# A change to a kernel

A Trainium2 kernel in Tile. Each change is traced through the code before it is run; then its result is given, and at the end why.

## The inputs

From the reference program:

~~~python
D_MODEL = 1024
BATCH = 1
SEQ = 256
DEPTH = 2
N_MIXERS = 2
N_HEADS = 8
HEAD_DIM = D_MODEL // N_HEADS
ATTN_WIDTH = N_HEADS * HEAD_DIM
BLOCK = 256
TOPK_BLOCKS = 3
QUERY_CHUNK = 32
CONV_WIDTH = 3
D_FF = int(math.ceil((8 * D_MODEL / 3) / 256) * 256)
N_ATTN_LAYERS = (DEPTH + 1) // 2
N_CONV_LAYERS = DEPTH // 2
EPS = 1e-6
kernel_name = "hybrid_moba_shortconv_adaln"
_drawn_inputs = setup_inputs
def setup_inputs(seed: int = 0) -> dict:
    key = jax.random.key(seed)
    ks = jax.random.split(key, 16)
    f32 = jnp.float32
    nrm = lambda k, shape, s: (jax.random.normal(k, shape, f32) * s)
    return {
        "x": nrm(ks[0], (BATCH, SEQ, D_MODEL), 1.0),
        "c": nrm(ks[1], (BATCH, D_MODEL), 1.0),
        "w_ada": nrm(ks[2], (DEPTH, D_MODEL, 6 * D_MODEL), 0.5 * D_MODEL ** -0.5),
        "b_ada": nrm(ks[3], (DEPTH, 6 * D_MODEL), 0.02),
        "norm_mix": 1.0 + nrm(ks[4], (DEPTH, D_MODEL), 0.02),
        "norm_ffn": 1.0 + nrm(ks[5], (DEPTH, D_MODEL), 0.02),
        "w_qkv": nrm(ks[6], (N_ATTN_LAYERS, D_MODEL, 3 * ATTN_WIDTH), D_MODEL ** -0.5),
        "w_o": nrm(ks[7], (N_ATTN_LAYERS, ATTN_WIDTH, D_MODEL), ATTN_WIDTH ** -0.5),
        "q_gain": 1.0 + nrm(ks[8], (N_ATTN_LAYERS, HEAD_DIM), 0.02),
        "k_gain": 1.0 + nrm(ks[9], (N_ATTN_LAYERS, HEAD_DIM), 0.02),
        "w_in": nrm(ks[10], (N_CONV_LAYERS, D_MODEL, 3 * D_MODEL), D_MODEL ** -0.5),
        "conv_w": nrm(ks[11], (N_CONV_LAYERS, CONV_WIDTH, D_MODEL), CONV_WIDTH ** -0.5),
        "w_out": nrm(ks[12], (N_CONV_LAYERS, D_MODEL, D_MODEL), D_MODEL ** -0.5),
        "w_gate_up": nrm(ks[13], (DEPTH, D_MODEL, 2 * D_FF), D_MODEL ** -0.5),
        "w_down": nrm(ks[14], (DEPTH, D_FF, D_MODEL), D_FF ** -0.5),
    }
def setup_inputs(seed=0):
    import zlib
    import numpy as np
    out = dict(_drawn_inputs(seed))
    spreads = {}
    factors = {'norm_mix': 4.619, 'norm_ffn': 6.491, 'q_gain': 8.0, 'k_gain': 8.0}
    for name, (base, spread) in spreads.items():
        noise = np.random.default_rng([zlib.crc32(name.encode()), seed]).standard_normal(out[name].shape)
        drawn = base * np.exp(spread * noise) if base else spread * noise
        out[name] = __import__('jax').numpy.asarray(drawn.astype(out[name].dtype))
    for name, factor in factors.items():
        out[name] = (out[name] * factor).astype(out[name].dtype)
    return out
~~~

## The kernel

This version passes the check below.

~~~python
from contextlib import ExitStack
import concourse.bass as bass
import concourse.tile as tile
from concourse import mybir
from concourse._compat import with_exitstack
from concourse.masks import make_identity
F32 = mybir.dt.float32
F32R = mybir.dt.float32r
BF16 = mybir.dt.bfloat16
AF = mybir.ActivationFunctionType
ALU = mybir.AluOpType
AX = mybir.AxisListType
P = 128
S = 256
D = 1024
KD = D // P
H = 8
HD = 128
DEPTH = 2
D_FF = 2816
KF = D_FF // P
CW = 256
EPS = 1e-6
MASKED = -1e30
SH_M, SC_M, G_M, SH_F, SC_F, G_F = range(6)
@with_exitstack
def trunk_kernel(ctx: ExitStack, tc: tile.TileContext, x, c, w_ada, b_ada, norm_mix, norm_ffn, w_qkv, w_o,
                 q_gain, k_gain, w_in, conv_w, w_out, w_gate_up, w_down, out):
    nc = tc.nc
    const = ctx.enter_context(tc.tile_pool(name="const", bufs=1))
    wpool = ctx.enter_context(tc.tile_pool(name="wpool", bufs=1))
    act = ctx.enter_context(tc.tile_pool(name="act", bufs=1))
    tmp = ctx.enter_context(tc.tile_pool(name="tmp", bufs=2))
    psum = ctx.enter_context(tc.tile_pool(name="psum", bufs=1, space=bass.MemoryType.PSUM))
    def ps_gemm(name):
        return psum.tile([P, 2, CW], F32, tag="gemm", name=name, bufs=4)
    def ps_misc(name):
        return psum.tile([P, 512], F32, tag="misc", name=name, bufs=2)
    def ps_alt2(name):
        return psum.tile([P, 2, CW], F32, tag="alt", name=name, bufs=2)
    def ps_alt(name):
        return psum.tile([P, 512], F32, tag="alt", name=name, bufs=2)
    crow = const.tile([KD, P], F32, name="crow")
    nc.sync.dma_start(crow, c[0].rearrange("(j p) -> j p", p=P))
    ident = const.tile([P, P], F32, name="ident")
    make_identity(nc, ident)
    one = const.tile([P, 1], F32, name="one")
    nc.vector.memset(one, 1.0)
    one_b = const.tile([P, 1], BF16, name="one_b")
    nc.vector.memset(one_b, 1.0)
    inv_d = const.tile([P, 1], F32, name="inv_d")
    nc.vector.memset(inv_d, 1.0 / D)
    eps = const.tile([P, 1], F32, name="eps")
    nc.vector.memset(eps, EPS)
    causal = const.tile([P, P], F32, name="causal")
    nc.gpsimd.memset(causal, 0.0)
    nc.gpsimd.affine_select(out=causal, in_=causal, pattern=[[-1, P]], compare_op=ALU.is_ge, fill=MASKED, base=0,
                            channel_multiplier=1)
    mask_r = const.tile([P, P], F32R, name="mask_r")
    ident_r = const.tile([P, P], F32R, name="ident_r")
    def columns(rows, n, name):
        dst = const.tile([P, n], F32, name=name)
        ps = ps_misc(name + "_ps")
        nc.tensor.transpose(ps[:, :n], rows[:n], ident[:n, :n])
        nc.vector.tensor_copy(dst, ps[:, :n])
        return dst
    c_ps = ps_misc("c_ps")
    nc.tensor.transpose(c_ps[:, :KD], crow, ident[:KD, :KD])
    sc = const.tile([P, KD], F32, name="sc")
    nc.scalar.activation(sc, c_ps[:, :KD], AF.Silu)
    def load(src, nk, ncol, name):
        wf = wpool.tile([P, 8, CW], F32, tag="wf", name=name, bufs=5)
        flat = wf.rearrange("p k c -> p (k c)")[:, :nk * ncol].rearrange("p (k c) -> p k c", c=ncol)
        nc.sync.dma_start(flat, src.rearrange("(k p) c -> p k c", p=P))
        return flat
    def prep(src, nk, name):
        wf = load(src, nk, CW, "wf_" + name)
        wh = wpool.tile([P, 8, CW], F32R, tag="wh", name="wh_" + name, bufs=3)
        wl = wpool.tile([P, 8, CW], F32R, tag="wl", name="wl_" + name, bufs=3)
        split_w(wf, wh, wl, nk)
        return wh, wl
    def split_w(wf, wh, wl, nk):
        half = nk // 2
        for a, b in ((0, half), (half, nk)):
            nc.scalar.activation(wh[:, a:b], wf[:, a:b], AF.Copy)
            nc.vector.tensor_sub(wl[:, a:b], wf[:, a:b], wh[:, a:b].bitcast(F32))
    mod = const.tile([P, DEPTH * 48], F32, name="mod")
    acc_of = {}
    def ada_piece(l, part, i):
        w = load(w_ada[l, i * 256:(i + 1) * 256, part * D:(part + 1) * D], 2, D, f"wa_{l}_{part}_{i}")
        if i == 0:
            acc_of[l, part] = tmp.tile([P, D], F32, tag="acc", name=f"acc_{l}_{part}", bufs=1)
        acc = acc_of[l, part]
        for kk in range(2):
            k = 2 * i + kk
            if k == 0:
                nc.vector.tensor_scalar(acc, w[:, kk], sc[:, k:k + 1], None, op0=ALU.mult)
            else:
                nc.vector.scalar_tensor_tensor(acc, w[:, kk], sc[:, k:k + 1], acc, op0=ALU.mult, op1=ALU.add)
        if i == 3:
            ps = ps_misc(f"mod_ps_{l}_{part}")
            parts = [tmp.tile([P, D], BF16, tag=f"part{n}", name=f"part{n}_{l}_{part}", bufs=1) for n in range(3)]
            for n, p in enumerate(parts):
                if n < 2:
                    nc.scalar.activation(p, acc, AF.Copy)
                    nc.vector.tensor_sub(acc if n == 0 else parts[2], acc, p)
            for j in range(KD):
                for n, p in enumerate(parts):
                    nc.tensor.matmul(ps[:, j:j + 1], p[:, j * P:(j + 1) * P], one_b, start=n == 0, stop=n == 2)
            col = l * 48 + part * KD
            nc.vector.tensor_add(mod[:, col:col + KD], ps[:, :KD], b_cols[:, col:col + KD])
            if part in (SC_M, SC_F):
                g = v_cols[:, (0 if part == SC_M else 16) + l * KD:][:, :KD]
                nc.vector.scalar_tensor_tensor(mod[:, col:col + KD], mod[:, col:col + KD], 1.0, g,
                                               op0=ALU.add, op1=ALU.mult)
    def mcol(l, part, k):
        i = l * 48 + part * KD + k
        return mod[:, i:i + 1]
    def ada_block(part, b):
        return load(w_ada[0, :, part * D + b * CW:][:, :CW], KD, CW, f"wa0_{part}_{b}")
    first = ada_block(SC_M, 0)
    brow = const.tile([DEPTH * 48, P], F32, name="brow")
    nc.sync.dma_start(brow, b_ada.rearrange("l (j p) -> (l j) p", p=P))
    vrow = const.tile([58, P], F32, name="vrow")
    nc.sync.dma_start(vrow[0:16], norm_mix.rearrange("l (j p) -> (l j) p", p=P))
    nc.sync.dma_start(vrow[16:32], norm_ffn.rearrange("l (j p) -> (l j) p", p=P))
    nc.sync.dma_start(vrow[32:56], conv_w[0].rearrange("w (j p) -> (w j) p", p=P))
    nc.sync.dma_start(vrow[56:57], q_gain)
    nc.sync.dma_start(vrow[57:58], k_gain)
    x_flat = act.tile([P, KD * (S + 2)], F32, tag="zh", name="x_tok")
    x_tok = x_flat[:, :2 * D].rearrange("p (t d) -> p t d", d=D)
    nc.sync.dma_start(x_tok, x[0].rearrange("(t p) d -> p t d", p=P))
    nc.vector.tensor_copy(mask_r, causal)
    nc.vector.tensor_copy(ident_r, ident)
    b_cols = columns(brow, DEPTH * 48, "b_cols")
    v_cols = columns(vrow, 58, "v_cols")
    qg = const.tile([P, 1], F32, name="qg")
    nc.vector.tensor_scalar(qg, v_cols[:, 56:57], HD ** -0.5, None, op0=ALU.mult)
    kg = v_cols[:, 57:58]
    def conv_col(j, k):
        return v_cols[:, 32 + j * KD + k:][:, :1]
    chunks = []
    def add(key, src, nk=KD):
        chunks.append(("w", key, src, nk))
    def ada(l, part):
        return [("a", l, part, i) for i in range(4)]
    def mix(adas, ws, skip=0):
        done = 0
        for i, w in enumerate(ws):
            chunks.append(w)
            want = (len(adas) * max(i + 1 - skip, 0)) // (len(ws) - skip)
            chunks.extend(adas[done:want])
            done = want
    def w(key, src, nk=KD):
        return ("w", key, src, nk)
    qkv = []
    for n, t in ((1, "k"), (2, "v")):
        for j in range(4):
            qkv.append(w((t, j), w_qkv[0][:, n * D + j * CW:][:, :CW]))
    mix(ada(0, G_M) + ada(0, SC_F), qkv)
    mix(ada(0, SH_F), [w(("o", j), w_o[0][:, j * CW:][:, :CW]) for j in range(4)])
    def ffn_chunks(l):
        gu, dn = [], []
        for j in range(KF // 2):
            gu.append(w(("g", l, j), w_gate_up[l][:, j * CW:][:, :CW]))
            gu.append(w(("u", l, j), w_gate_up[l][:, D_FF + j * CW:][:, :CW]))
        for j in range(4):
            for i, (a, n) in enumerate(((0, 8), (8, 8), (16, 6))):
                dn.append(w(("d", l, j, i), w_down[l][a * P:(a + n) * P, j * CW:(j + 1) * CW], n))
        return gu, dn
    gu, dn = ffn_chunks(0)
    mix(ada(0, G_F) + ada(1, SH_M) + ada(1, SC_M), gu, 4)
    mix(ada(1, G_M), dn)
    cin = []
    for j in range(4):
        for n, t in ((1, "cg"), (2, "cu"), (0, "cb")):
            cin.append(w((t, j), w_in[0][:, n * D + j * CW:][:, :CW]))
    mix(ada(1, SC_F), cin, 4)
    mix(ada(1, SH_F), [w(("co", j), w_out[0][:, j * CW:][:, :CW]) for j in range(4)])
    gu, dn = ffn_chunks(1)
    mix(ada(1, G_F), gu, 4)
    mix([], dn)
    ready = {}
    pos = [0]
    order = [i for i, ch in enumerate(chunks) if ch[0] == "w"]
    place = {chunks[i][1]: n for n, i in enumerate(order)}
    AHEAD = 2
    def produce(upto):
        while pos[0] < len(chunks) and pos[0] <= upto:
            ch = chunks[pos[0]]
            if ch[0] == "a":
                ada_piece(*ch[1:])
            else:
                ready[ch[1]] = prep(ch[2], ch[3], "_".join(map(str, ch[1])))
            pos[0] += 1
    def get(key):
        n = place[key]
        produce(order[min(n + AHEAD, len(order) - 1)])
        return ready.pop(key)
    def mm3(ps, lhs, rhs, first, last):
        (ah, al), (bh, bl) = lhs, rhs
        nc.tensor.matmul(ps, ah, bh, start=first, stop=False, skip_group_check=True)
        nc.tensor.matmul(ps, ah, bl, start=False, stop=False, skip_group_check=True)
        nc.tensor.matmul(ps, al, bh, start=False, stop=last, skip_group_check=True)
    def feat_gemm(parts, xs, nk):
        xh, xl = xs
        for k in range(nk):
            for ps, (wh, wl) in parts:
                for o in range(2):
                    cs = slice(o * P, (o + 1) * P)
                    mm3(ps[:, o], (wh[:, k, cs], wl[:, k, cs]), (xh[:, k], xl[:, k]),
                        k == 0 and o == 0, k == nk - 1)
    def tok_gemm(parts, xs, nk):
        xh, xl = xs
        for k in range(nk):
            for ps, (wh, wl) in parts:
                for t in range(2):
                    ts = slice(t * P, (t + 1) * P)
                    mm3(ps[:, t], (xh[:, k, ts], xl[:, k, ts]), (wh[:, k], wl[:, k]),
                        k == 0 and t == 0, k == nk - 1)
    def new_pair(tag, name, nk):
        return (act.tile([P, nk, S], F32R, tag=tag + "h", name=name + "h"),
                act.tile([P, nk, S], F32R, tag=tag + "l", name=name + "l"))
    RAW = KD * (S + 2)
    def wide_pair(name):
        flat = [act.tile([P, RAW], F32R, tag="z" + p, name=name + p) for p in "hl"]
        return (tuple(f[:, :KD * S].rearrange("p (k s) -> p k s", s=S) for f in flat),
                tuple(f.rearrange("p (k s) -> p k s", s=S + 2) for f in flat))
    def raw_in(pair):
        flat = [t.rearrange("p k s -> p (k s)") for t in pair]
        return tuple(f[:, KF * S - RAW:].rearrange("p (k s) -> p k s", s=S + 2) for f in flat)
    xT = act.tile([P, KD, S], F32, name="xT")
    def rstd_rows(r, name):
        ps = ps_misc(name)
        for t in range(2):
            nc.tensor.transpose(ps[:, t * P:(t + 1) * P], r[:, t:t + 1].to_broadcast([P, P]), ident)
        return ps[:, :S]
    def modulated_tile(hs, l, sh, scl, rows, k, name):
        t = tmp.tile([P, S], F32, tag="t", name="t_" + name, bufs=3)
        nc.vector.scalar_tensor_tensor(t, xT[:, k], mcol(l, scl, k), rows, op0=ALU.mult, op1=ALU.mult)
        nc.scalar.activation(hs[0][:, k], t, AF.Identity, bias=mcol(l, sh, k))
        nc.vector.scalar_tensor_tensor(hs[1][:, k], t, mcol(l, sh, k), hs[0][:, k].bitcast(F32),
                                       op0=ALU.add, op1=ALU.subtract)
    def modulated(l, sh, scl, rows, name):
        hs = new_pair("h", name, KD)
        for k in range(KD):
            modulated_tile(hs, l, sh, scl, rows, k, f"{name}_{k}")
        return hs
    class Norm:
        def __init__(self, name, l, sh, scl, raw):
            self.name, self.n, self.l, self.sh, self.scl, self.raw = name, 0, l, sh, scl, raw
        def take(self, k):
            sq = tmp.tile([P, S], F32, tag="sq", name=f"sq_{self.name}_{k}", bufs=2)
            nc.scalar.activation(sq, xT[:, k], AF.Square)
            if self.n == 0:
                self.sum = sq
            elif self.n == 1:
                s = tmp.tile([P, S], F32, tag="ssum", name=f"ss_{self.name}_{k}", bufs=1)
                nc.gpsimd.tensor_tensor(s, self.sum, sq, op=ALU.add)
                self.sum = s
            elif self.n < KD - 1:
                nc.gpsimd.tensor_tensor(self.sum, self.sum, sq, op=ALU.add)
            else:
                self.last = sq
            self.n += 1
            rh, rl = self.raw
            a = mcol(self.l, self.scl, k)
            nc.scalar.activation(rh[:, k, :S], xT[:, k], AF.Copy, scale=a)
            nc.vector.scalar_tensor_tensor(rl[:, k, :S], xT[:, k], a, rh[:, k, :S].bitcast(F32), op0=ALU.mult,
                                           op1=ALU.subtract)
            if k == 5:
                i = self.l * 48 + self.sh * KD
                sh = mod[:, i:i + KD].unsqueeze(2).to_broadcast([P, KD, 2])
                nc.scalar.activation(rh[:, :, S:], sh, AF.Copy)
                nc.vector.tensor_sub(rl[:, :, S:], sh, rh[:, :, S:].bitcast(F32))
        def rstd(self):
            ps = ps_misc("ms_" + self.name)
            for t in range(2):
                ts = slice(t * P, (t + 1) * P)
                nc.tensor.matmul(ps[:, t:t + 1], self.sum[:, ts], inv_d, start=True, stop=False)
                nc.tensor.matmul(ps[:, t:t + 1], self.last[:, ts], inv_d, start=False, stop=True)
            sd = tmp.tile([P, 2], F32, tag="sd", name="sd_" + self.name)
            r = tmp.tile([P, 2], F32, tag="rs", name="rs_" + self.name)
            with tc.high_priority(400):
                nc.scalar.activation(sd, ps[:, :2], AF.Sqrt, bias=eps)
                nc.vector.reciprocal(r, sd)
            self.r = r
        def rows(self):
            rows = tmp.tile([P, S], F32, tag="rrow", name="rrow_" + self.name, bufs=1)
            rr = rstd_rows(self.r, "rr_" + self.name)
            with tc.high_priority(400):
                nc.scalar.activation(rows, rr, AF.Copy)
            return rows
    def residual(ps, l, gate, k):
        nc.vector.scalar_tensor_tensor(xT[:, k], ps, mcol(l, gate, k), xT[:, k], op0=ALU.mult, op1=ALU.add)
    def out_proj(keys, xs, l, gate, done):
        groups = [[0, 1], [2], [3]] if len(keys[0]) == 1 else [[j] for j in range(4)]
        for js in groups:
            pss = {(j, o): psum.tile([P, S], F32, tag="gemm", name=f"op_{keys[j][0][0][0]}_{l}_{j}_{o}", bufs=4)
                   for j in js for o in range(2)}
            base = 0
            total = sum(nk for _, nk in keys[0])
            for i, (_, nk) in enumerate(keys[0]):
                ws = {j: get(keys[j][i][0]) for j in js}
                tiles = [(j, o, k) for j in js for o in range(2) for k in range(nk)]
                if js[0] == 0:
                    tiles.sort(key=lambda t: t[2])
                for j, o, k in tiles:
                    wh, wl = ws[j]
                    cs = slice(o * P, (o + 1) * P)
                    mm3(pss[j, o], (wh[:, k, cs], wl[:, k, cs]), (xs[0][:, base + k], xs[1][:, base + k]),
                        base + k == 0, base + k == total - 1)
                base += nk
            for (j, o), ps in pss.items():
                residual(ps, l, gate, 2 * j + o)
                done(2 * j + o)
    def split(dst, k, src, name, psum_src=False):
        nc.scalar.activation(dst[0][:, k], src, AF.Copy)
        nc.vector.tensor_sub(dst[1][:, k], src, dst[0][:, k].bitcast(F32))
    def raw_gemm(keys, norm, name):
        raw = norm.raw
        pss = [[psum.tile([P, S + 2], F32, tag="gemm", name=f"raw_{name}_{i}{o}", bufs=4) for o in range(2)]
               for i in range(2)]
        ws = [get(k) for k in keys]
        for k in range(KD):
            if k == 2:
                norm.rstd()
            if k == 4:
                rows = norm.rows()
                with tc.high_priority(400):
                    hs = modulated(norm.l, norm.sh, norm.scl, rows, name)
            for ps, (wh, wl) in zip(pss, ws):
                for o in range(2):
                    cs = slice(o * P, (o + 1) * P)
                    mm3(ps[o], (wh[:, k, cs], wl[:, k, cs]), (raw[0][:, k], raw[1][:, k]), k == 0, k == KD - 1)
        res = []
        for i, tag in enumerate("sa"):
            y = tmp.tile([P, 2, S], F32, tag=tag, name=f"rawy_{name}_{i}")
            b = tmp.tile([P, 2], F32, tag="rawb", name=f"rawb_{name}_{i}")
            for o in range(2):
                nc.vector.tensor_copy(b[:, o:o + 1], pss[i][o][:, S:S + 1])
                nc.vector.tensor_mul(y[:, o], pss[i][o][:, :S], rows)
            res.append((y, b))
        return res[0], res[1], hs
    def ffn(l, norm, av, done):
        for j in range(KF // 2):
            if j == 0:
                (s, bs), (a, ba), hs = raw_gemm([("g", l, j), ("u", l, j)], norm, f"f{l}")
                for o in range(2):
                    nc.scalar.activation(s[:, o], s[:, o], AF.Silu, bias=bs[:, o:o + 1])
                    nc.vector.scalar_tensor_tensor(a[:, o], a[:, o], ba[:, o:o + 1], s[:, o], op0=ALU.add,
                                                   op1=ALU.mult)
            else:
                new = ps_alt2 if j == 1 else ps_gemm
                pg, pu = new(f"pg_{l}_{j}"), new(f"pu_{l}_{j}")
                feat_gemm([(pg, get(("g", l, j)))], hs, KD)
                feat_gemm([(pu, get(("u", l, j)))], hs, KD)
                s = tmp.tile([P, 2, S], F32, tag="s", name=f"s_{l}_{j}")
                nc.scalar.activation(s, pg, AF.Silu)
                a = tmp.tile([P, 2, S], F32, tag="a", name=f"a_{l}_{j}")
                nc.vector.tensor_mul(a, s, pu)
            split(av, slice(2 * j, 2 * j + 2), a, f"{l}_{j}")
        out_proj([[(("d", l, j, i), n) for i, n in enumerate((8, 8, 6))] for j in range(4)], av, l, G_F, done)
    def mod_block(ps, part, b):
        col = part * KD + 2 * b
        m = mod[:, col:col + 2]
        nc.vector.tensor_add(m, ps, b_cols[:, col:col + 2])
        if part == SC_M:
            nc.vector.scalar_tensor_tensor(m, m, 1.0, v_cols[:, 2 * b:2 * b + 2], op0=ALU.add, op1=ALU.mult)
    def on_vector(part, b, w):
        acc = tmp.tile([P, 2, P], F32, tag="t", name=f"acc_{part}_{b}", bufs=3)
        for k in range(KD):
            for o in range(2):
                wo = w[:, k, o * P:(o + 1) * P]
                if k == 0:
                    nc.vector.tensor_scalar(acc[:, o], wo, sc[:, k:k + 1], None, op0=ALU.mult)
                else:
                    nc.vector.scalar_tensor_tensor(acc[:, o], wo, sc[:, k:k + 1], acc[:, o], op0=ALU.mult, op1=ALU.add)
        ps = ps_misc(f"mod_ps_{part}_{b}")
        for o in range(2):
            nc.tensor.matmul(ps[:, o:o + 1], acc[:, o], one, start=True, stop=True)
        mod_block(ps[:, :2], part, b)
    def on_tensor(part, b, w):
        ps = ps_alt(f"mod_ps_{part}_{b}")
        for k in range(KD):
            nc.tensor.matmul(ps[:, :CW], sc[:, k:k + 1].to_broadcast([P, P]), w[:, k], start=k == 0, stop=k == KD - 1)
        cols = tmp.tile([P, 2], F32, tag="mx", name=f"cols_{part}_{b}")
        for o in range(2):
            diag = tmp.tile([P, P], F32, tag="sqh", name=f"diag_{part}_{b}_{o}")
            nc.vector.scalar_tensor_tensor(diag, ps[:, o * P:(o + 1) * P], 1.0, ident, op0=ALU.mult, op1=ALU.mult,
                                           accum_out=cols[:, o:o + 1])
        mod_block(cols, part, b)
    def x_features(b):
        ps = ps_alt(f"xT_ps_{b}")
        for kk in range(2):
            for t in range(2):
                nc.tensor.transpose(ps[:, kk * S + t * P:][:, :P], x_tok[:, t, (2 * b + kk) * P:][:, :P], ident)
        nc.scalar.activation(xT[:, 2 * b:2 * b + 2], ps.rearrange("p (k s) -> p k s", s=S), AF.Copy)
    hs = new_pair("h", "m0", KD)
    pqs = [ps_gemm(f"pq_{j}") for j in range(4)]
    on_tensor(SC_M, 0, first)
    ssq = const.tile([P, 2], F32, name="ssq0")
    for t in range(2):
        sq = tmp.tile([P, D], F32, tag="acc", name=f"sq0_{t}", bufs=1)
        nc.scalar.activation(sq, x_tok[:, t], AF.Square, accum_out=ssq[:, t:t + 1])
    std = const.tile([P, 2], F32, name="std0")
    nc.scalar.activation(std, ssq, AF.Sqrt, bias=eps, scale=1.0 / D)
    rstd0 = const.tile([P, 2], F32, name="rstd0")
    nc.vector.reciprocal(rstd0, std)
    x_features(0)
    rows0 = rstd_rows(rstd0, "rr_0")
    on_tensor(SH_M, 0, ada_block(SH_M, 0))
    for b in range(4):
        wf = load(w_qkv[0][b * CW:(b + 1) * CW, 0:D], 2, D, f"wf_q_{b}")
        wh = wpool.tile([P, 8, CW], F32R, tag="wh", name=f"wh_q_{b}", bufs=3)
        wl = wpool.tile([P, 8, CW], F32R, tag="wl", name=f"wl_q_{b}", bufs=3)
        for kk in range(2):
            modulated_tile(hs, 0, SH_M, SC_M, rows0, 2 * b + kk, f"m0_{2 * b + kk}")
        split_w(wf.rearrange("p k (j c) -> p (k j) c", c=CW), wh, wl, 8)
        for kk in range(2):
            k = 2 * b + kk
            for j in range(4):
                for t in range(2):
                    ts = slice(t * P, (t + 1) * P)
                    mm3(pqs[j][:, t], (hs[0][:, k, ts], hs[1][:, k, ts]), (wh[:, 4 * kk + j], wl[:, 4 * kk + j]),
                        k == 0 and t == 0, k == KD - 1)
            if kk == 0 and b < 3:
                x_features(b + 1)
                on_vector(SC_M, b + 1, ada_block(SC_M, b + 1))
                on_tensor(SH_M, b + 1, ada_block(SH_M, b + 1))
    qT = act.tile([P, 2, H, S], F32, tag="ah", name="qkT")
    vp = act.tile([P, 2 * D + H * 3 * P], F32, tag="al", name="vp")
    v_sb = vp[:, :2 * D].rearrange("p (t d) -> p t d", d=D)
    probs = vp[:, 2 * D:].rearrange("p (h s) -> p h s", s=3 * P)
    rq = const.tile([P, 4, 2, 2], F32, name="rq")
    def tok_rstd(dst, src, name):
        ss = tmp.tile([P, 4], F32, tag="ss", name="ss_" + name)
        for t in range(2):
            for h in range(2):
                sq = tmp.tile([P, HD], F32, tag="sqh", name=f"sqh_{name}_{t}{h}")
                nc.scalar.activation(sq, src[:, t, h * HD:(h + 1) * HD], AF.Square,
                                     accum_out=ss[:, 2 * t + h:2 * t + h + 1])
        sd = tmp.tile([P, 4], F32, tag="sd4", name="sd_" + name)
        nc.scalar.activation(sd, ss, AF.Sqrt, bias=eps, scale=1.0 / HD)
        nc.vector.reciprocal(dst, sd)
    def to_features(n, j, src):
        name = f"{n}_{j}"
        tk = tmp.tile([P, 2, CW], F32, tag="s", name="tk_" + name)
        if n == 0:
            tok_rstd(rq[:, j].rearrange("p t h -> p (t h)"), src, name)
            nc.scalar.activation(tk, src, AF.Copy)
        else:
            rk = tmp.tile([P, 4], F32, tag="rk", name="rk_" + name)
            tok_rstd(rk, src, name)
            for t in range(2):
                for h in range(2):
                    cs = slice(h * HD, (h + 1) * HD)
                    nc.vector.tensor_scalar(tk[:, t, cs], src[:, t, cs], rk[:, 2 * t + h:2 * t + h + 1], None,
                                            op0=ALU.mult)
        pt = ps_misc("pt_" + name)
        for h in range(2):
            for t in range(2):
                nc.tensor.transpose(pt[:, h * S + t * P:][:, :P], tk[:, t, h * HD:(h + 1) * HD], ident)
        nc.scalar.activation(qT[:, n, 2 * j:2 * j + 2], pt.rearrange("p (h s) -> p h s", s=S), AF.Copy,
                             scale=kg if n else qg)
    def softmax(h):
        q, k = qT[:, 0, h], qT[:, 1, h]
        ps = ps_alt(f"s_{h}")
        nc.tensor.matmul(ps[:, 0:P], q[:, 0:P], k[:, 0:P], start=True, stop=False, skip_group_check=True)
        nc.tensor.matmul(ps[:, P:3 * P], q[:, P:S], k, start=False, stop=False, skip_group_check=True)
        nc.tensor.matmul(ps[:, 0:P], ident_r, mask_r, start=False, stop=True, skip_group_check=True)
        nc.tensor.matmul(ps[:, 2 * P:3 * P], ident_r, mask_r, start=False, stop=True, skip_group_check=True)
        mx = tmp.tile([P, 2], F32, tag="mx", name=f"mx_{h}")
        nb = tmp.tile([P, 2], F32, tag="nb", name=f"nb_{h}")
        sums = tmp.tile([P, 2], F32, tag="sums", name=f"sums_{h}")
        rs = tmp.tile([P, 2], F32, tag="rsm", name=f"rsm_{h}")
        pr = tmp.tile([P, 3 * P], F32, tag="a", name=f"pr_{h}")
        spans = (slice(0, P), slice(P, 3 * P))
        for t, sp in enumerate(spans):
            nc.vector.reduce_max(mx[:, t:t + 1], ps[:, sp], axis=AX.X)
        r = rq[:, h // 2, :, h % 2]
        nc.vector.scalar_tensor_tensor(nb, mx, -1.0, r, op0=ALU.mult, op1=ALU.mult)
        for t, sp in enumerate(spans):
            nc.scalar.activation(pr[:, sp], ps[:, sp], AF.Exp, bias=nb[:, t:t + 1], scale=r[:, t:t + 1],
                                 accum_out=sums[:, t:t + 1])
        nc.vector.reciprocal(rs, sums)
        for t, sp in enumerate(spans):
            nc.vector.tensor_scalar(pr[:, sp], pr[:, sp], rs[:, t:t + 1], None, op0=ALU.mult)
        pt = ps_misc(f"prt_{h}")
        for i in range(3):
            nc.tensor.transpose(pt[:, i * P:(i + 1) * P], pr[:, i * P:(i + 1) * P], ident)
        nc.scalar.activation(probs[:, h], pt[:, :3 * P], AF.Copy)
    for j in range(4):
        to_features(0, j, pqs[j])
    for j in range(4):
        pk = ps_gemm(f"pk_{j}")
        tok_gemm([(pk, get(("k", j)))], hs, KD)
        to_features(1, j, pk)
        for h in (2 * j, 2 * j + 1):
            softmax(h)
    ov, _ = wide_pair("ov")
    for j in range(4):
        pv = ps_gemm(f"pv_{j}")
        tok_gemm([(pv, get(("v", j)))], hs, KD)
        nc.scalar.activation(v_sb[:, :, j * CW:(j + 1) * CW], pv, AF.Copy)
        for h in (2 * j, 2 * j + 1):
            po = ps_misc(f"po_{h}")
            cs = slice(h * HD, (h + 1) * HD)
            nc.tensor.matmul(po[:, :S], v_sb[:, 0, cs], probs[:, h, :S], start=True, stop=False)
            nc.tensor.matmul(po[:, P:S], v_sb[:, 1, cs], probs[:, h, S:], start=False, stop=True)
            split(ov, h, po[:, :S], f"o{h}")
    av = new_pair("a", "a0", KF)
    n0 = Norm("n0", 0, SH_F, SC_F, raw_in(av))
    out_proj([[(("o", j), KD)] for j in range(4)], ov, 0, G_M, n0.take)
    zv, zraw = wide_pair("zv")
    n1 = Norm("n1", 1, SH_M, SC_M, zraw)
    ffn(0, n0, av, n1.take)
    ups = [act.tile([P, 2, S + 2], F32, tag=f"up{i}", name=f"up{i}") for i in range(2)]
    for u in ups:
        nc.vector.memset(u[:, :, 0:2], 0.0)
    for j in range(4):
        up = ups[j % 2]
        if j == 0:
            (cg, bc), (cu, bu), hs = raw_gemm([("cg", j), ("cu", j)], n1, "m1")
            for o in range(2):
                nc.scalar.activation(cg[:, o], cg[:, o], AF.Identity, bias=bc[:, o:o + 1])
                nc.vector.scalar_tensor_tensor(up[:, o, 2:], cu[:, o], bu[:, o:o + 1], cg[:, o], op0=ALU.add,
                                               op1=ALU.mult)
        else:
            pc, pu = ps_gemm(f"pc_{j}"), ps_gemm(f"pu_{j}")
            feat_gemm([(pc, get(("cg", j)))], hs, KD)
            feat_gemm([(pu, get(("cu", j)))], hs, KD)
            cg = tmp.tile([P, 2, S], F32, tag="s", name=f"cg_{j}")
            nc.scalar.activation(cg, pc, AF.Copy)
            with tc.high_priority(400):
                nc.vector.tensor_mul(up[:, :, 2:], cg, pu)
        pb = ps_alt2(f"pb_{j}")
        feat_gemm([(pb, get(("cb", j)))], hs, KD)
        y = tmp.tile([P, 2, S], F32, tag="a", name=f"y_{j}")
        with tc.high_priority(400):
            for o in range(2):
                k = 2 * j + o
                nc.scalar.activation(y[:, o], up[:, o, 0:S], AF.Copy, scale=conv_col(0, k))
            for i in (1, 2):
                for o in range(2):
                    nc.vector.scalar_tensor_tensor(y[:, o], up[:, o, i:i + S], conv_col(i, 2 * j + o), y[:, o],
                                                   op0=ALU.mult, op1=ALU.add)
        z = tmp.tile([P, 2, S], F32, tag="s", name=f"z_{j}")
        with tc.high_priority(400):
            nc.vector.tensor_mul(z, y, pb)
            split(zv, slice(2 * j, 2 * j + 2), z, f"z{j}")
    av = new_pair("a", "a1", KF)
    n2 = Norm("n2", 1, SH_F, SC_F, raw_in(av))
    out_proj([[(("co", j), KD)] for j in range(4)], zv, 1, G_M, n2.take)
    of = out[0].rearrange("(t p) d -> p t d", p=P)
    o_sb = {}
    def store(k):
        ps = ps_misc(f"out_ps_{k}")
        for t in range(2):
            nc.tensor.transpose(ps[:, t * P:(t + 1) * P], xT[:, k, t * P:(t + 1) * P], ident)
        j, o = divmod(k, 2)
        if o == 0:
            o_sb[j] = tmp.tile([P, 2, 2 * P], F32, tag="s", name=f"osb_{j}")
        nc.scalar.activation(o_sb[j][:, :, o * P:(o + 1) * P], ps[:, :S].rearrange("p (t f) -> p t f", t=2), AF.Copy)
        if j == 3:
            nc.sync.dma_start(of[:, :, k * P:(k + 1) * P], o_sb[j][:, :, o * P:(o + 1) * P])
        elif o == 1:
            nc.sync.dma_start(of[:, :, j * 2 * P:(j + 1) * 2 * P], o_sb[j])
    ffn(1, n2, av, store)
_INS = ["x", "c", "w_ada", "b_ada", "norm_mix", "norm_ffn", "w_qkv", "w_o", "q_gain", "k_gain", "w_in", "conv_w",
        "w_out", "w_gate_up", "w_down"]
_OUTS = [((1, S, D), "float32")]
def kernel(**inputs):
    import numpy as _np
    import concourse.bacc as _bacc
    import concourse.tile as _tile
    from concourse import mybir as _mybir
    from concourse.bass_utils import run_bass_kernel_spmd as _run
    nc = _bacc.Bacc("TRN2", target_bir_lowering=False, num_devices=1)
    arrays, args = {}, []
    for name in _INS:
        a = _np.ascontiguousarray(inputs[name])
        arrays[f"in_{name}_dram"] = a
        args.append(nc.dram_tensor(f"in_{name}_dram", a.shape, _mybir.dt.from_np(a.dtype), kind="ExternalInput").ap())
    for i, (shape, dtype) in enumerate(_OUTS):
        dt = _mybir.dt.from_np(_np.dtype(dtype))
        args.append(nc.dram_tensor(f"out_{i}_dram", shape, dt, kind="ExternalOutput").ap())
    with _tile.TileContext(nc) as tc:
        trunk_kernel(tc, *args)
    r = _run(nc, [arrays], core_ids=[0])
    return r.results[0]["out_0_dram"]
~~~

## The check

Each version is built for the chip and then run in the instruction-level simulator with its race detector on. The run must end, and the outputs must be finite and agree with the reference within bounds. A version can fail by a data race, a semaphore race, a deadlock, NaN or inf, wrong values, a read of memory that it has not written, or a refusal by the build. The simulator fills memory that was never written with NaN and refuses most reads of bytes that still belong to an earlier tile. Tile gives a tile its slot at its first write; tiles of one tag take their slots in the order in which the code first writes them, while other ready work may be reordered; a deadlock over slots is found when the kernel is built.

## Change 1, to the kernel above

~~~diff
--- before.py
+++ after.py
@@ -86,6 +86,7 @@
             nc.vector.tensor_sub(wl[:, a:b], wf[:, a:b], wh[:, a:b].bitcast(F32))
     mod = const.tile([P, DEPTH * 48], F32, name="mod")
     acc_of = {}
+    late, gets = [], [0]
     def ada_piece(l, part, i):
         w = load(w_ada[l, i * 256:(i + 1) * 256, part * D:(part + 1) * D], 2, D, f"wa_{l}_{part}_{i}")
         if i == 0:
@@ -98,21 +99,26 @@
             else:
                 nc.vector.scalar_tensor_tensor(acc, w[:, kk], sc[:, k:k + 1], acc, op0=ALU.mult, op1=ALU.add)
         if i == 3:
-            ps = ps_misc(f"mod_ps_{l}_{part}")
             parts = [tmp.tile([P, D], BF16, tag=f"part{n}", name=f"part{n}_{l}_{part}", bufs=1) for n in range(3)]
             for n, p in enumerate(parts):
                 if n < 2:
                     nc.scalar.activation(p, acc, AF.Copy)
                     nc.vector.tensor_sub(acc if n == 0 else parts[2], acc, p)
-            for j in range(KD):
-                for n, p in enumerate(parts):
-                    nc.tensor.matmul(ps[:, j:j + 1], p[:, j * P:(j + 1) * P], one_b, start=n == 0, stop=n == 2)
-            col = l * 48 + part * KD
-            nc.vector.tensor_add(mod[:, col:col + KD], ps[:, :KD], b_cols[:, col:col + KD])
-            if part in (SC_M, SC_F):
-                g = v_cols[:, (0 if part == SC_M else 16) + l * KD:][:, :KD]
-                nc.vector.scalar_tensor_tensor(mod[:, col:col + KD], mod[:, col:col + KD], 1.0, g,
-                                               op0=ALU.add, op1=ALU.mult)
+            late.append((gets[0], l, part, parts))
+    def ada_end(l, part, parts):
+        ps = ps_misc(f"mod_ps_{l}_{part}")
+        for j in range(KD):
+            for n, p in enumerate(parts):
+                nc.tensor.matmul(ps[:, j:j + 1], p[:, j * P:(j + 1) * P], one_b, start=n == 0, stop=n == 2)
+        col = l * 48 + part * KD
+        nc.vector.tensor_add(mod[:, col:col + KD], ps[:, :KD], b_cols[:, col:col + KD])
+        if part in (SC_M, SC_F):
+            g = v_cols[:, (0 if part == SC_M else 16) + l * KD:][:, :KD]
+            nc.vector.scalar_tensor_tensor(mod[:, col:col + KD], mod[:, col:col + KD], 1.0, g,
+                                           op0=ALU.add, op1=ALU.mult)
+    def ada_ends(age=0):
+        while late and gets[0] - late[0][0] >= age:
+            ada_end(*late.pop(0)[1:])
     def mcol(l, part, k):
         i = l * 48 + part * KD + k
         return mod[:, i:i + 1]
@@ -195,6 +201,8 @@
             pos[0] += 1
     def get(key):
         n = place[key]
+        ada_ends(3)
+        gets[0] += 1
         produce(order[min(n + AHEAD, len(order) - 1)])
         return ready.pop(key)
     def mm3(ps, lhs, rhs, first, last):
@@ -269,6 +277,7 @@
             nc.vector.scalar_tensor_tensor(rl[:, k, :S], xT[:, k], a, rh[:, k, :S].bitcast(F32), op0=ALU.mult,
                                            op1=ALU.subtract)
             if k == 5:
+                ada_ends()
                 i = self.l * 48 + self.sh * KD
                 sh = mod[:, i:i + KD].unsqueeze(2).to_broadcast([P, KD, 2])
                 nc.scalar.activation(rh[:, :, S:], sh, AF.Copy)
@@ -319,6 +328,7 @@
         nc.vector.tensor_sub(dst[1][:, k], src, dst[0][:, k].bitcast(F32))
     def raw_gemm(keys, norm, name):
         raw = norm.raw
+        ada_ends()
         pss = [[psum.tile([P, S + 2], F32, tag="gemm", name=f"raw_{name}_{i}{o}", bufs=4) for o in range(2)]
                for i in range(2)]
         ws = [get(k) for k in keys]
~~~

### Trace

1. The hunks in order.
 - Hunk 1 adds the Python list `late` and the counter `gets`.
 - Hunk 2 cuts `ada_piece` after the bf16 parts (tags `part0`..`part2`, bufs=1) and appends `(gets[0], l, part, parts)`. The misc PSUM tile, the 24 matmuls, and the writes of `mod` go to `ada_end`. `ada_ends(age)` drains entries at least `age` gets old.
 - Hunk 3 calls `ada_ends(3)` at the head of `get` and then increments `gets[0]`.
 - Hunk 4 drains everything in `Norm.take` at k == 5.
 - Hunk 5 drains everything at the start of `raw_gemm`.

2. Operands of the moved block. `ps_misc` still gives one bank of tag misc, and the matmuls keep `start=n == 0, stop=n == 2` and the same bf16 operands. The columns are handled one at a time, so each group closes before the next one starts. `ada_end` is traced as a whole, with no other group in its bank. The closure names `b_cols` and `v_cols` are bound before the first `get`. Operand legality is unchanged.

3. The schedule of pieces. Number the weight chunks n: k0..k3 are 0..3, v0..v3 are 4..7, o0..o3 are 8..11. `mix(ada(0, G_M) + ada(0, SC_F), qkv)` has 8 pieces over 8 weights with skip 0, so `want` = i + 1 and one piece follows each weight. Chunk indices: k0 is 0, G_M piece 0 is 1, k1 is 2, and so on; k3 is 6, G_M piece 3 is 7, v0 is 8, v3 is 14, SC_F piece 3 is 15, o0 is 16.

4. The stamps. `get` of number n runs `produce(order[n + 2])`, so the piece behind weight n + 1 is produced in get n. The counter has been incremented by then and is n + 1. G_M piece 3 stands behind weight 3: produced in get 2, stamp 3. SC_F piece 3 stands behind weight 7: get 5 runs up to `order[7]` = 14 and stops before it; get 6 runs up to `order[8]` = 16 and includes it. Its stamp is 7.

5. Does the single buffer of `part0`..`part2` deadlock? `ada_ends(3)` at the head of get n tests n - stamp >= 3. G_M (stamp 3) drains at the head of get 6, before get 6 produces the SC_F parts. SC_F (stamp 7) drains at the head of get 10. SH_F piece 3 is behind weight 11 and is produced in get 10, after that drain. Each old part's readers are traced before the next first write, so this wait has an end.

6. Is `mod` for G_M written before the residual reads it? The first `residual` comes in `out_proj` for o, whose first group's gets are 8 and 9. The entry drained at get 6. `mcol(l, gate, k)` with G_M therefore has its writer traced earlier.

7. Is `mod` for SC_F of layer 0 written before its first reader? The readers are in `Norm.take` of n0: `a = mcol(self.l, self.scl, k)`, then `nc.scalar.activation(rh[:, k, :S], xT[:, k], AF.Copy, scale=a)`. `out_proj` with one key per column block uses `groups = [[0, 1], [2], [3]]`. The first group calls `get(("o", 0))` = get 8 and `get(("o", 1))` = get 9. At the head of get 8 the test is 8 - 7 = 1 >= 3, false. At get 9 it is 2 >= 3, false. Next comes the loop over `pss.items()`: `residual` and `done(0)`, `done(1)`, `done(2)`, `done(3)`. The drain inside `take` needs k == 5, and the drain at get 10 comes only with group [2]. `raw_gemm` comes later still.

8. So in `take(0)` the column at 0*48 + SC_F*8 + 0 = 4*8 = 32 is read with no earlier write. Can another line have filled it? `mod` is allocated without a memset. `mod_block` writes only `part * KD + 2 * b` for SC_M and SH_M, columns 0..15. G_M wrote 16..23. Columns 32..35 are read by `take(0)`..`take(3)`, and their writer, `nc.vector.tensor_add(mod[:, col:col + KD], ...)`, is traced at get 10. Tile builds dependencies from the access order in the code, so the later write is ordered behind the read and does not feed it. `mod` lies in the bufs=1 const pool under its own name, so nothing else supplied those bytes. They hold the simulator's fill when the ScalarE instruction takes them as its per-partition scale. In the earlier code the writer was traced inside get 6.

9. The other norms, briefly. For n1, `mix(..., gu, 4)` has 12 pieces over 22 weights n = 12..33. The last, SC_M of layer 1, follows weight 33, is produced in get 32 and has stamp 33. The first down group uses gets 34, 35, 36, and the head of get 36 drains it (36 - 33 = 3). `take(0)` follows the three gets, so that reader is served.

10. A middle set: SH_M of layer 1 is the eighth piece. 12(i - 3)/18 reaches 8 at i = 15, weight 27, get 26, stamp 27, drained at get 30. The SC_M parts of get 32 come later. G_F's fourth piece is at i = 9, weight 21, stamp 21, drained at get 24. G_M of layer 1 follows weight 45, has stamp 45, and is drained by the `raw_gemm` for m1 at the latest. These hold.

11. For n2, SC_F of layer 1 has 4 pieces over weights 46..57 with skip 4. The last follows weight 57, is produced in get 56 and has stamp 57. The group [0, 1] of co uses gets 58 and 59 with ages 1 and 2, and `take(0)` reads SC_F undrained. The fault of step 7 occurs a second time, later in the program.

12. SH_F for n0: the entry stamped 11 is drained by the new call at k == 5. Group [2] (get 10, which produced it) handles k = 4 and 5, so the `sh` read right after that call has its writer. The bias read by `modulated` is also later.

13. Weighing. The build sees only legal operands, and the slots drain in order. The first wrong event is the ScalarE copy in n0's `take(0)`, reading `mod` column 32 before any instruction has written it. It is fixed by program order, so it holds on every schedule. NaN in the results would only be its consequence. The forecast is a read of never-written memory, with NaN as the other name it might be reported under.

Verdict before the run: it reads memory that it has not written, or goes out of bounds (chance of passing: 3 in 100).

### Result

The version read memory that it had not written, or went out of bounds.

~~~text
RuntimeError: Attempt to read data for sbuf tensor mod_96 (id: 16) accessed memory that's uninitialized
~~~

## Trying a fix

Steps 7, 8 and 11 found it: the message's `mod_96` is the tile `mod`, read by `take(0)` before the SC_F entry drains (stamps 7 and 57). The printed line gives no column. Draining when `self.n == 0` serves both n0 and n2.

~~~diff
--- before.py
+++ after.py
@@ -259,4 +259,6 @@
             self.name, self.n, self.l, self.sh, self.scl, self.raw = name, 0, l, sh, scl, raw
         def take(self, k):
+            if self.n == 0:
+                ada_ends()
             sq = tmp.tile([P, S], F32, tag="sq", name=f"sq_{self.name}_{k}", bufs=2)
             nc.scalar.activation(sq, xT[:, k], AF.Square)
~~~

The drain puts the SC_F writer ahead of the first `mcol` read in n0 and n2; n1 already finds its entry drained. SH_F parts come only in gets 10 and 60, so the k == 5 drain still serves them. The matmuls take a misc bank while no misc tile is left waiting for later code, and `out_proj` accumulates under tag gemm. Gates checked by gets keep their writers first, so little risk remains beyond an unseen scheduling fault. Chance of passing: 93 in 100.

The patched version passed the check.

The pass confirms that a drain at the head of `take(0)` supplies the missing writer. The patched version was not run on a chip. The patch cures the fault in n0 and n2, and n1's call finds the queue empty. At those two calls `gets[0]` is already three past the stamp, 10 against 7 and 60 against 57, so the two SC_F entries keep the age that `ada_ends(3)` asks for. The printed code shows no further place to mend. The call's share for n2 was not tested alone.

## Why change 1 failed

The rule, from the order in which the code is traced: the `tensor_add` into `mod` must precede its reader there, since a later write cannot feed an earlier read. Before the change the add stood inside `ada_piece`, so the get that produced a part's fourth piece also issued it. A chip would be harmed: by the code the scale is taken from bytes nobody has written, and the later add cannot reach that read.

The trace in hindsight. The forecast was right. Step 7 decided it, with the stamp from step 4. The failing run settles the first fault by tensor name only, without naming the instruction. Step 11's second fault follows from the code but was never reached by that run. The patched version puts a drain ahead of both readers and passes, which fits step 11 without testing it alone.

To carry over. When a write is moved into a queue drained by age, find for each entry the drain call whose test first lets it out, and see that this call stands before the entry's first reader. A reader behind few calls, as after the first `out_proj` group here, is where it is easily missed.
